# Deferred transposes of the early Q and K tiles in the layer-1 QKV projection, with rotating staging slots and a borrowed tile for the first modulation weights

A Trainium2 kernel in Tile, reviewed for correctness before it was run.

## The reference

~~~python
import jax, jax.numpy as jnp
from jax import lax
import numpy as np
D_MODEL = 1024
BATCH = 1
SEQ = 1024
DEPTH = 2
GRID_W = 64
CTX_LEN = 256
N_MIXERS = 4
Q_BLOCK = 128
ROPE_THETA = 10000.0
NORM_EPS = 1e-6
CONV_WIDTH = 31
CONV_PAD = CONV_WIDTH // 2
GQA_HEADS = 16
GQA_KV_HEADS = 4
GQA_GROUP = GQA_HEADS // GQA_KV_HEADS
GQA_HEAD_DIM = D_MODEL // GQA_HEADS
POOL_WINDOWS = (2, 4, 8, 16)
POOL_GROUP = D_MODEL // len(POOL_WINDOWS)
MLA_HEADS = 16
MLA_NOPE = 64
MLA_ROPE = 32
MLA_V = 64
MLA_QK = MLA_NOPE + MLA_ROPE
MLA_Q_LORA = 768
MLA_KV_LORA = 256
D_FF = 4 * D_MODEL
N_CONV = (DEPTH + 3) // N_MIXERS
N_GQA = (DEPTH + 2) // N_MIXERS
N_POOL = (DEPTH + 1) // N_MIXERS
N_MLA = DEPTH // N_MIXERS
kernel_name = 'hybrid_interleaved_dit_ctx_prefix'
def rms_norm(x, g):
    xf = x.astype(jnp.float32)
    y = xf * lax.rsqrt(jnp.mean(xf * xf, axis=-1, keepdims=True) + NORM_EPS)
    return (y * g.astype(jnp.float32)).astype(x.dtype)
def layer_norm(x, g, b):
    xf = x.astype(jnp.float32)
    mu = jnp.mean(xf, axis=-1, keepdims=True)
    var = jnp.mean(jnp.square(xf - mu), axis=-1, keepdims=True)
    y = (xf - mu) * lax.rsqrt(var + NORM_EPS)
    return (y * g.astype(jnp.float32) + b.astype(jnp.float32)).astype(x.dtype)
def modulate(h, shift, scale):
    return h * (1 + scale[..., None, :]) + shift[..., None, :]
def axial_tables(row, col, rot_dim):
    quarter = rot_dim // 4
    inv = ROPE_THETA ** (-jnp.arange(quarter, dtype=jnp.float32) / quarter)
    ang_r = row[:, None] * inv
    ang_c = col[:, None] * inv
    return (jnp.cos(ang_r), jnp.sin(ang_r), jnp.cos(ang_c), jnp.sin(ang_c))
def _rotate(v, cos, sin):
    a, b = jnp.split(v, 2, axis=-1)
    cos = cos.astype(v.dtype)
    sin = sin.astype(v.dtype)
    return jnp.concatenate([a * cos - b * sin, b * cos + a * sin], axis=-1)
def apply_axial_rope(x, tables):
    cr, sr, cc, sc = tables
    xr, xc = jnp.split(x, 2, axis=-1)
    return jnp.concatenate([_rotate(xr, cr, sr), _rotate(xc, cc, sc)], axis=-1)
def softmax_attend(q, k, v):
    s = jnp.einsum('bkgqd,bkld->bkgql', q, k).astype(jnp.float32) * (q.shape[-1] ** -0.5)
    p = jax.nn.softmax(s, axis=-1).astype(v.dtype)
    return jnp.einsum('bkgql,bkld->bkgqd', p, v)
def blocked_attend(q, k, v):
    b, kh, g, t, dq = q.shape
    nb = t // Q_BLOCK
    qb = q.reshape(b, kh, g, nb, Q_BLOCK, dq).transpose(3, 0, 1, 2, 4, 5)
    out = lax.map(lambda qq: softmax_attend(qq, k, v), qb)
    return out.transpose(1, 2, 3, 0, 4, 5).reshape(b, kh, g, t, v.shape[-1])
def merge_heads(o):
    b, kh, g, t, dv = o.shape
    return o.transpose(0, 3, 1, 2, 4).reshape(b, t, kh * g * dv)
def conv_module(h, w_pw1, w_dw, b_dw, ln_g, ln_b, w_pw2):
    u = h @ w_pw1
    a, gate = jnp.split(u, 2, axis=-1)
    u = a * jax.nn.sigmoid(gate)
    u = lax.conv_general_dilated(
        u, w_dw[:, None, :].astype(u.dtype), window_strides=(1,),
        padding=[(CONV_PAD, CONV_PAD)], dimension_numbers=('NWC', 'WIO', 'NWC'),
        feature_group_count=D_MODEL) + b_dw
    u = jax.nn.silu(layer_norm(u, ln_g, ln_b))
    return u @ w_pw2
def gqa_project(h, w_qkv, q_norm, k_norm):
    b, t, _ = h.shape
    nq = GQA_HEADS * GQA_HEAD_DIM
    nk = GQA_KV_HEADS * GQA_HEAD_DIM
    qkv = h @ w_qkv
    q = qkv[..., :nq].reshape(b, t, GQA_KV_HEADS, GQA_GROUP, GQA_HEAD_DIM).transpose(0, 2, 3, 1, 4)
    k = qkv[..., nq:nq + nk].reshape(b, t, GQA_KV_HEADS, GQA_HEAD_DIM).transpose(0, 2, 1, 3)
    v = qkv[..., nq + nk:].reshape(b, t, GQA_KV_HEADS, GQA_HEAD_DIM).transpose(0, 2, 1, 3)
    return rms_norm(q, q_norm), rms_norm(k, k_norm), v
def gqa_mixer(hl, hc, w_qkv, q_norm, k_norm, w_o, tables, with_ctx):
    ql, kl, vl = gqa_project(hl, w_qkv, q_norm, k_norm)
    qc, kc, vc = gqa_project(hc, w_qkv, q_norm, k_norm)
    ql = apply_axial_rope(ql, tables)
    kl = apply_axial_rope(kl, tables)
    k_all = jnp.concatenate([kc, kl], axis=2)
    v_all = jnp.concatenate([vc, vl], axis=2)
    ol = merge_heads(blocked_attend(ql, k_all, v_all)) @ w_o
    oc = merge_heads(softmax_attend(qc, kc, vc)) @ w_o if with_ctx else None
    return ol, oc
def pool_mixer(h, w_pool, scale):
    b, t, _ = h.shape
    hf = h.astype(jnp.float32)
    cs = jnp.concatenate([jnp.zeros((b, 1, D_MODEL), jnp.float32), jnp.cumsum(hf, axis=1)], axis=1)
    pos = jnp.arange(t)
    outs = []
    for g, w in enumerate(POOL_WINDOWS):
        lo = jnp.clip(pos - w // 2, 0, t)
        hi = jnp.clip(pos + w - w // 2, 0, t)
        csg = cs[..., g * POOL_GROUP:(g + 1) * POOL_GROUP]
        win = jnp.take(csg, hi, axis=1) - jnp.take(csg, lo, axis=1)
        cnt = (hi - lo).astype(jnp.float32)[:, None]
        outs.append(win / cnt - hf[..., g * POOL_GROUP:(g + 1) * POOL_GROUP])
    p = jnp.stack(outs, axis=2).astype(h.dtype)
    y = jnp.einsum('btgc,gcd->btgd', p, w_pool).reshape(b, t, D_MODEL)
    return y * scale
def mla_project(h, w_dq, q_lora_norm, w_uq, w_dkv, kv_lora_norm, w_ukv, q_norm, k_norm):
    b, t, _ = h.shape
    cq = rms_norm(h @ w_dq, q_lora_norm)
    q = (cq @ w_uq).reshape(b, t, MLA_HEADS, MLA_QK).transpose(0, 2, 1, 3)
    dkv = h @ w_dkv
    ckv = rms_norm(dkv[..., :MLA_KV_LORA], kv_lora_norm)
    k_rope = dkv[..., MLA_KV_LORA:]
    kv = (ckv @ w_ukv).reshape(b, t, MLA_HEADS, MLA_NOPE + MLA_V).transpose(0, 2, 1, 3)
    k_nope, v = kv[..., :MLA_NOPE], kv[..., MLA_NOPE:]
    k = jnp.concatenate([k_nope, jnp.broadcast_to(k_rope[:, None], (b, MLA_HEADS, t, MLA_ROPE))], axis=-1)
    return rms_norm(q, q_norm), rms_norm(k, k_norm), v
def rope_tail(x, tables):
    return jnp.concatenate([x[..., :MLA_NOPE], apply_axial_rope(x[..., MLA_NOPE:], tables)], axis=-1)
def mla_mixer(hl, hc, w_dq, q_lora_norm, w_uq, w_dkv, kv_lora_norm, w_ukv, q_norm, k_norm, w_o,
              tables, with_ctx):
    args = (w_dq, q_lora_norm, w_uq, w_dkv, kv_lora_norm, w_ukv, q_norm, k_norm)
    ql, kl, vl = mla_project(hl, *args)
    qc, kc, vc = mla_project(hc, *args)
    ql = rope_tail(ql, tables)[:, :, None]
    kl = rope_tail(kl, tables)
    k_all = jnp.concatenate([kc, kl], axis=2)
    v_all = jnp.concatenate([vc, vl], axis=2)
    ol = merge_heads(blocked_attend(ql, k_all, v_all)) @ w_o
    oc = merge_heads(softmax_attend(qc[:, :, None], kc, vc)) @ w_o if with_ctx else None
    return ol, oc
def sq_relu_mlp(h, w1, w2):
    return jnp.square(jax.nn.relu(h @ w1)) @ w2
def setup_inputs(seed: int = 0) -> dict:
    key = jax.random.key(seed)
    ks = jax.random.split(key, 31)
    f32 = jnp.float32
    def nrm(k, shape, scale):
        return jax.random.normal(k, shape, f32) * scale
    def gain(k, shape):
        return 1.0 + 0.05 * jax.random.normal(k, shape, f32)
    d = D_MODEL
    return {
        'x': nrm(ks[0], (BATCH, SEQ, d), 1.0),
        'c': nrm(ks[1], (BATCH, d), 1.0),
        'ctx': nrm(ks[2], (BATCH, CTX_LEN, d), 1.0),
        'c_ctx': nrm(ks[3], (d,), 1.0),
        'norm1_g': gain(ks[4], (DEPTH, d)),
        'norm2_g': gain(ks[5], (DEPTH, d)),
        'w_mod': nrm(ks[6], (DEPTH, d, 6 * d), 0.5 * d ** -0.5),
        'b_mod': nrm(ks[7], (DEPTH, 6 * d), 0.02),
        'w_ff1': nrm(ks[8], (DEPTH, d, D_FF), d ** -0.5),
        'w_ff2': nrm(ks[9], (DEPTH, D_FF, d), D_FF ** -0.5),
        'conv_w_pw1': nrm(ks[10], (N_CONV, d, 2 * d), d ** -0.5),
        'conv_w_dw': nrm(ks[11], (N_CONV, CONV_WIDTH, d), CONV_WIDTH ** -0.5),
        'conv_b_dw': nrm(ks[12], (N_CONV, d), 0.02),
        'conv_ln_g': gain(ks[13], (N_CONV, d)),
        'conv_ln_b': nrm(ks[14], (N_CONV, d), 0.02),
        'conv_w_pw2': nrm(ks[15], (N_CONV, d, d), d ** -0.5),
        'gqa_w_qkv': nrm(ks[16], (N_GQA, d, (GQA_HEADS + 2 * GQA_KV_HEADS) * GQA_HEAD_DIM), d ** -0.5),
        'gqa_q_norm': gain(ks[17], (N_GQA, GQA_HEAD_DIM)),
        'gqa_k_norm': gain(ks[18], (N_GQA, GQA_HEAD_DIM)),
        'gqa_w_o': nrm(ks[19], (N_GQA, GQA_HEADS * GQA_HEAD_DIM, d), (GQA_HEADS * GQA_HEAD_DIM) ** -0.5),
        'pool_w': nrm(ks[20], (N_POOL, len(POOL_WINDOWS), POOL_GROUP, POOL_GROUP), POOL_GROUP ** -0.5),
        'pool_scale': gain(ks[21], (N_POOL, d)),
        'mla_w_dq': nrm(ks[22], (N_MLA, d, MLA_Q_LORA), d ** -0.5),
        'mla_q_lora_norm': gain(ks[23], (N_MLA, MLA_Q_LORA)),
        'mla_w_uq': nrm(ks[24], (N_MLA, MLA_Q_LORA, MLA_HEADS * MLA_QK), MLA_Q_LORA ** -0.5),
        'mla_w_dkv': nrm(ks[25], (N_MLA, d, MLA_KV_LORA + MLA_ROPE), d ** -0.5),
        'mla_kv_lora_norm': gain(ks[26], (N_MLA, MLA_KV_LORA)),
        'mla_w_ukv': nrm(ks[27], (N_MLA, MLA_KV_LORA, MLA_HEADS * (MLA_NOPE + MLA_V)), MLA_KV_LORA ** -0.5),
        'mla_q_norm': gain(ks[28], (N_MLA, MLA_QK)),
        'mla_k_norm': gain(ks[29], (N_MLA, MLA_QK)),
        'mla_w_o': nrm(ks[30], (N_MLA, MLA_HEADS * MLA_V, d), (MLA_HEADS * MLA_V) ** -0.5),
    }
def reference(x, c, ctx, c_ctx, norm1_g, norm2_g, w_mod, b_mod, w_ff1, w_ff2,
              conv_w_pw1, conv_w_dw, conv_b_dw, conv_ln_g, conv_ln_b, conv_w_pw2,
              gqa_w_qkv, gqa_q_norm, gqa_k_norm, gqa_w_o, pool_w, pool_scale,
              mla_w_dq, mla_q_lora_norm, mla_w_uq, mla_w_dkv, mla_kv_lora_norm, mla_w_ukv,
              mla_q_norm, mla_k_norm, mla_w_o):
    seq = x.shape[1]
    rows = seq // GRID_W
    row_ids = jnp.repeat(jnp.arange(rows, dtype=jnp.float32), GRID_W)
    col_ids = jnp.tile(jnp.arange(GRID_W, dtype=jnp.float32), rows)
    tab_gqa = axial_tables(row_ids, col_ids, GQA_HEAD_DIM)
    tab_mla = axial_tables(row_ids, col_ids, MLA_ROPE)
    sc = jax.nn.silu(c)
    scc = jax.nn.silu(c_ctx)
    xl, xc = x, ctx
    for i in range(DEPTH):
        m = i % N_MIXERS
        j = i // N_MIXERS
        with_ctx = i < DEPTH - 1
        mod_l = jnp.split(sc @ w_mod[i] + b_mod[i], 6, axis=-1)
        mod_c = jnp.split(scc @ w_mod[i] + b_mod[i], 6, axis=-1)
        hl = modulate(rms_norm(xl, norm1_g[i]), mod_l[0], mod_l[1])
        hc = modulate(rms_norm(xc, norm1_g[i]), mod_c[0], mod_c[1])
        if m == 0:
            cargs = (conv_w_pw1[j], conv_w_dw[j], conv_b_dw[j], conv_ln_g[j], conv_ln_b[j], conv_w_pw2[j])
            ol = conv_module(hl, *cargs)
            oc = conv_module(hc, *cargs) if with_ctx else None
        elif m == 1:
            ol, oc = gqa_mixer(hl, hc, gqa_w_qkv[j], gqa_q_norm[j], gqa_k_norm[j], gqa_w_o[j],
                               tab_gqa, with_ctx)
        elif m == 2:
            ol = pool_mixer(hl, pool_w[j], pool_scale[j])
            oc = pool_mixer(hc, pool_w[j], pool_scale[j]) if with_ctx else None
        else:
            ol, oc = mla_mixer(hl, hc, mla_w_dq[j], mla_q_lora_norm[j], mla_w_uq[j], mla_w_dkv[j],
                               mla_kv_lora_norm[j], mla_w_ukv[j], mla_q_norm[j], mla_k_norm[j],
                               mla_w_o[j], tab_mla, with_ctx)
        xl = xl + mod_l[2][:, None, :] * ol
        if with_ctx:
            xc = xc + mod_c[2] * oc
        hl = modulate(rms_norm(xl, norm2_g[i]), mod_l[3], mod_l[4])
        xl = xl + mod_l[5][:, None, :] * sq_relu_mlp(hl, w_ff1[i], w_ff2[i])
        if with_ctx:
            hc = modulate(rms_norm(xc, norm2_g[i]), mod_c[3], mod_c[4])
            xc = xc + mod_c[5] * sq_relu_mlp(hc, w_ff1[i], w_ff2[i])
    return xl
_drawn_inputs = setup_inputs
def setup_inputs(seed=0):
    import zlib
    import numpy as np
    out = dict(_drawn_inputs(seed))
    spreads = {}
    factors = {'ctx': 8.0,
     'c_ctx': 2.8,
     'norm1_g': 5.306,
     'conv_b_dw': 8.0,
     'conv_ln_g': 4.895,
     'conv_ln_b': 8.0,
     'gqa_q_norm': 8.0,
     'gqa_k_norm': 8.0}
    for name, (base, spread) in spreads.items():
        noise = np.random.default_rng([zlib.crc32(name.encode()), seed]).standard_normal(out[name].shape)
        drawn = base * np.exp(spread * noise) if base else spread * noise
        out[name] = __import__('jax').numpy.asarray(drawn.astype(out[name].dtype))
    for name, factor in factors.items():
        out[name] = (out[name] * factor).astype(out[name].dtype)
    return out
~~~

## The kernel before

This version passed the check below.

Parts that the change does not touch are left out, as marked.

~~~python
import math
from contextlib import ExitStack
from itertools import chain
import numpy as np
import concourse.bass as bass
import concourse.tile as tile
from concourse import mybir
from concourse.masks import make_identity
F32 = mybir.dt.float32
F32R = mybir.dt.float32r
BF16 = mybir.dt.bfloat16
AF = mybir.ActivationFunctionType
ALU = mybir.AluOpType
AX = mybir.AxisListType
PSUM = bass.MemoryType.PSUM
DRAM = bass.MemoryType.DRAM
P = 128
D = 1024
KT = D // P
SEQ = 1024
CTX = 256
TOK = SEQ + CTX
NF = 32
TAPS = 31
HALO = TAPS
HEADS = 16
KVH = 4
GRP = HEADS // KVH
HD = 64
EPS = 1e-6
PW = [[(0, 432)], [(432, 608), (1024, 1280)], [(608, 1024)]]
OB = [[(0, 416)], [(416, 592), (1024, 1280)], [(592, 1024)]]
BW = 432
UW = 494
UPOS = [[31], [31, 222], [31]]
CVN = [432, 464, 432]
CVP = [[(16, 0, 416)], [(0, 0, 176), (207, 176, 256)], [(0, 0, 432)]]
def size(blk):
    return sum(e - s for s, e in blk)
def segs_of(blk):
    out, a = [], 0
    for s, e in blk:
        out.append((a, e - s, int(s >= SEQ)))
        a += e - s
    return out
VEC = {}
# ... lines 47 to 50 left out
NVEC = _off
B = [4.0, 3.64, 3.4, 3.6, 0.41]
AHEAD = [80, 60, 130]
UHP = 100
SPL = [8, 9, 10, 11]
MQ = 0.73
G3 = [4.2, 4.2, 4.2, 4.2]
FRONT0, FRONT = 2, 4
HCC = [5, 1, 3, 6, 5]
IDLE = 0.875
MGS = ((0, 3), (3, 2), (5, 3))
ND = ((), (1, 3, 5, 7), (0, 1, 2, 3, 4, 5, 6, 7))
N2D, AD = [1, 1], [1, 0]
CP, N2P, AP = [0, 1, 0], [1, 1], [0, 0]
QE = {'A': [0], 'D': [0, 2, 3], 'C': [3]}
LT = ['x', 'x', 's']
DEF = 2
DS = [8, 12]
NCS = [2, 9, 0, 0, 0]
MXC = [0, 0, 0, 2, 2, 2, 3, 2, 2, 5, 4, 1, 0, 2, 2, 2, 3, 3, 3, 3]
LAG = 5
PT = ['rawm', 'sc', 'qs', 'raw', 'raw', 'raw']
MX0, MXS = 4, 38
HM, HS = 2, [1]
LM, LN, L0, L1 = 4, 2, 2, 38
WL = [0, 1, 2, 3, 4, 5, 6, 7]
PRE = [15, 30]
BUFS = {"w8": 5, "raw": 3, "rawm": 1, "xu": 3, "hl": 2, "hb": 1, "tmp": 5, "acc": 3, "sc": 1, "qs": 1, "ks": 1,
        "vt": 1, "sb": 1, "cc": 1, "m3": 2, "halo": 1, "v4": 1, "r4s": 1, "r4y": 1, "pc": 10, "p1": 1}
KEEP = ("w8", "raw", "xu", "tmp", "acc", "v4", "r4s", "r4y")
NP = NF // 2
CP2 = 4
NPRO = 8
AH1, AH2 = 150, 200
OPS = ("B11", "B21", "T1", "T3", "T2", "B22", "T4")
class Kern:
    def __init__(self, ctx, tc, A, out):
        self.ctx, self.tc, self.nc, self.A, self.out = ctx, tc, tc.nc, A, out
        self.bg = []
        self.credit = 0.0
    def pump(self, budget):
        self.credit = min(self.credit + budget, 8.0)
        while self.credit > 0 and self.bg:
            for g in list(self.bg):
                try:
                    v = next(g)
                except StopIteration:
                    self.bg.remove(g)
                    break
                if v is not None:
                    self.credit -= v
                    break
            else:
                return
    def drain(self, g):
        while g in self.bg:
            self.pump(8.0)
    def need(self, *keys):
        for k in keys:
            while k not in self.mdone:
                next(self.modq)
    def run(self, g):
        for _ in g:
            pass
    def t(self, tag, shape, name, dt=F32):
        return (self.sb if tag in KEEP else self.so).tile(shape, dt, tag=tag, name=name, bufs=BUFS.get(tag, 2))
    def ps(self, tag, name):
        return self.pp.tile([P, 512], F32, tag=tag, name=name, bufs={"mm": 4, "cv": 2}.get(tag, 1))
# ... lines 119 to 126 left out
    def parts(self, name):
        t = self.t("hl", [P, 2, KT, BW], name, F32R)
        return self.halves(t[:, 0], t[:, 1])
    def unit(self, src, eng=None):
        nc = self.nc
        cols = lambda ts: lambda c, n=1: ts[c * len(ts) // 8][:, c * P % (1024 // len(ts)):][:, :n * P]
        with self.tc.high_priority(self.ahead):
            raw = self.t("raw", [P, 1024], "raw")
            nc.sync.dma_start(out=raw, in_=src)
            self.nu += 1
            if self.six and self.nu % 6 == 0:
                parts = [[self.t(t, [P, 1024 // len(ts)], "wx", F32R) for t in ts] for ts in self.six]
            else:
                w = self.t("w8", [P, 2, 1024], "wsp", F32R)
                parts = [[w[:, 0]], [w[:, 1]]]
            hi, lo = [cols(ts) for ts in parts]
            n = 8 // len(parts[0])
            for c in range(0, 8, n):
                nc.scalar.activation(hi(c, n), raw[:, c * P:(c + n) * P], AF.Copy)
            n = 8 // len(parts[1])
            for c in range(0, 8, n):
                (eng or nc.gpsimd).tensor_tensor(lo(c, n), raw[:, c * P:(c + n) * P], hi(c, n).bitcast(F32), ALU.subtract)
        return hi, lo
    def mm3(self, ps, pairs, first=True, last=True):
        n = len(pairs)
        for i, ((wh, wl), (ah, al)) in enumerate(pairs):
            for t in range(3):
                self.nc.tensor.matmul(ps, lhsT=(wh, wl, wh)[t], rhs=(ah, ah, al)[t], start=first and i == t == 0,
                                      stop=last and i == n - 1 and t == 2)
    def kpairs(self, w, a, N):
        return [((w[0](k), w[1](k)), (a[0](k)[:, :N], a[1](k)[:, :N])) for k in range(KT)]
    def small_rstd(self, v, tag):
        nc = self.nc
        sh = list(v.shape)
        w = sh[0]
        s = self.t(tag + "s", [P] + sh[1:], "rs_s")[:w]
        y = self.t(tag + "y", [P] + sh[1:], "rs_y")[:w]
        nc.scalar.activation(s, v, AF.Sqrt)
        nc.vector.reciprocal(y, s)
        nc.vector.tensor_tensor(s, v, y, ALU.mult)
        nc.vector.scalar_tensor_tensor(s, s, -0.5, y, ALU.mult, ALU.mult)
        nc.vector.scalar_tensor_tensor(y, s, 1.5, y, ALU.add, ALU.mult)
        return y
    def rstd_spread(self, acc, N, box):
        nc = self.nc
        r = yield from self.rstd_col(acc, N)
        yield from self.spread(r, N, box)
    def rstd_col(self, acc, N):
# ... lines 175 to 185 left out
    def spread(self, r, N, box):
# ... lines 187 to 194 left out
        nc.tensor.matmul(rb[:, :N], lhsT=self.ones[:w, :], rhs=dg[:w, :N], start=True, stop=True)
        box.append(rb)
        yield 0.5
    def sumsq(self, get, N, box, pl=False):
# ... lines 199 to 209 left out
        nc.vector.tensor_tensor(acc[0][:, :N], acc[0][:, :N], acc[1][:, :N], ALU.add)
        box.append(acc[0])
        yield G3[3]
    def modnorm(self, get, N, segs, G, S, dsts, inplace=False, dve_lo=(), wait=None, acc=None, pl=None):
        nc = self.nc
        box = []
        if acc is None:
            yield from self.sumsq(get, N, box, not dve_lo if pl is None else pl)
            acc = box[0]
        yield from self.rstd_spread(acc, N, box)
# ... lines 220 to 226 left out
        for dst, d0, dn in dsts:
            for k in range(KT):
                src = get(k)[:, d0:d0 + dn]
                if not inplace:
                    x = self.t("tmp", [P, 512], "xr")
                    nc.vector.tensor_tensor(x[:, :dn], rb[:, d0:d0 + dn], src, ALU.mult)
                    src = x[:, :dn]
                t = self.t("tmp", [P, 512], "t")
                for o, hi in ((t[:, :dn], 0), (dst[0](k)[:, :dn], 1)):
                    for a, n, c in segs:
                        a, e = max(a, d0) - d0, min(a + n, d0 + dn) - d0
                        if a < e:
                            nc.scalar.activation(o[:, a:e], src[:, a:e], AF.Identity, bias=S[c][:, k:k + 1],
# ... lines 240 to 253 left out
    def mods(self, i1, chunks, cond, dst):
        nc = self.nc
        sc = self.t("sc", [P, D], "sc")
        nc.sync.dma_start(out=sc, in_=self.A[cond].broadcast_to([P, D]))
        nc.scalar.activation(sc, sc, AF.Silu)
        units = [(j, u, z) for j in chunks for u in range(8) for z in range(2)]
        def load(i):
            j, u, z = units[i]
            raw = self.t(("ks", "vt", "sb")[i % 3], [P, 512], "rawh")
            nc.sync.dma_start(out=raw, in_=self.A["wmod1"][j * 8 + u, :, z * 512:z * 512 + 512])
            return raw
        raws = [load(0), load(1)]
        for i, (j, u, z) in enumerate(units):
            if i + 2 < len(units):
                raws.append(load(i + 2))
            if u == z == 0:
                part = self.t("mp", [P, 2, 8], "mp")
            raw = raws.pop(0)
            nc.vector.tensor_tensor_reduce(raw, raw, sc[:, z * 512:z * 512 + 512], 1.0, 0.0, ALU.mult, ALU.add,
                                           accum_out=part[:, z, u:u + 1])
            yield MQ
            if u == 7 and z:
                nc.vector.tensor_tensor(part[:, 0], part[:, 0], part[:, 1], ALU.add)
                self.mod_done(i1, j, dst, part[:, 0])
                self.mdone.add((i1, cond, j))
                yield 0.2
    def pe_mods(self, chunks, tag):
        nc = self.nc
        rows = [self.ps("mm", "row") for _ in chunks]
        for kk in range(4):
            for i, c in enumerate(chunks):
                if c in SPL:
                    w = self.unit(self.A["wmod0"][c, kk])
                    for z in range(2):
                        k = 2 * kk + z
                        for y in range(2):
                            nc.tensor.matmul(rows[i][0:4, :], lhsT=self.cp[:, k], rhs=w[y](4 * z, 4), start=k == y == 0,
                                             stop=k == KT - 1 and y == 1)
                    yield
                    continue
                raw = self.t(tag, [P, 2, 512], "rawp")
                nc.sync.dma_start(out=raw, in_=self.A["wmod0"][c, kk].rearrange("p (k n) -> p k n", k=2))
                for z in range(2):
                    k = 2 * kk + z
                    nc.tensor.matmul(rows[i][0:2, :], lhsT=self.cc[:, k], rhs=raw[:, z], start=k == 0, stop=k == KT - 1)
                yield
        rs = []
        for i, c in enumerate(chunks):
            r = self.t("tmp", [P, 512], "mrow")
            n = 4 if c in SPL else 2
            if i % 2:
                nc.vector.tensor_copy(r[0:n], rows[i][0:n])
            else:
                nc.scalar.activation(r[0:n], rows[i][0:n], AF.Copy)
            rs.append(r)
        yield
        for i, c in enumerate(chunks):
            n = 4 if c in SPL else 2
            if i % 2 == 0:
# ... lines 313 to 315 left out
            if i % 2 and n == 4:
# ... lines 317 to 321 left out
                self.mdone.add((0, c // 2))
            elif i % 2:
                for q, dst in enumerate((self.m0, self.c0)):
                    self.mod_done(0, c // 2, dst, tp[:, :, q])
                self.mdone.add((0, c // 2))
    def mlp(self, i, X, h, N, segs, gates, budget, hook=None, done=None, eng=None, off=False, each=None,
            idle=lambda c: False):
        nc = self.nc
        CH = 4
        for c in range(NF // CH):
            hT = []
            for f in range(c * CH, c * CH + CH):
# ... lines 334 to 342 left out
                nc.vector.tensor_tensor(ht[:, 1, :N], s[:, :N], ht[:, 0, :N].bitcast(F32), ALU.subtract)
                hT.append(ht)
                self.pump(budget)
                if each:
# ... lines 347 to 349 left out
            for m2, mn in MGS:
# ... lines 351 to 356 left out
                for z in range(mn):
                    m = m2 + z
                    if off and z % 2:
# ... lines 360 to 362 left out
                        nc.gpsimd.tensor_tensor(X[:, m, :N], X[:, m, :N], y[:, :N], ALU.add)
                    for a, n, cc in segs if not (off and z % 2) else []:
                        nc.vector.scalar_tensor_tensor(X[:, m, a:a + n], pss[z][:, a:a + n], gates[cc][:, m:m + 1],
                                                       X[:, m, a:a + n], ALU.mult, ALU.add)
# ... lines 367 to 369 left out
            if hook:
                hook(c)
    def xu(self, name, width=BW):
        return self.t("xu", [P, KT * 512], name)[:, :KT * width].rearrange("p (k n) -> p k n", k=KT)
    def load_x(self, name, blk, parts=1, x=None):
# ... lines 375 to 383 left out
    def norm1_block(self, b, **kw):
# ... lines 385 to 387 left out
        N = size(PW[b])
# ... lines 389 to 391 left out
    def pw1(self, b, budget, after=None, each=None):
        nc = self.nc
        N = size(PW[b])
# ... lines 395 to 428 left out
    def conv_block(self, b):
        nc = self.nc
        N = CVN[b]
# ... lines 432 to 462 left out
        V = lambda k: u[:, k, off + 30:off + 30 + N]
        NS = -(-N // 4) * 4
        VS = lambda k: u[:, k, off + 30:off + 30 + NS]
# ... lines 466 to 485 left out
    def pw2(self, b, budget=0.0):
        nc = self.nc
        N = size(OB[b])
        if b == 2:
            self.X2 = self.xu("X2", 512)
            X = self.load_x("X", OB[b], x=self.X2[:, :, 80:512])
        else:
            X = self.load_x("X", OB[b])
# ... lines 494 to 504 left out
    def norm2_block(self, b, **kw):
        N = size(OB[b])
        X = self.X[b]
# ... lines 508 to 512 left out
    def layer0(self):
# ... lines 514 to 522 left out
        nc.vector.tensor_tensor(self.cp[:, :, 2:4], self.cc, self.cp[:, :, 0:2].bitcast(F32), ALU.subtract)
        fm = self.pe_mods((0, 1, 2, 3), "raw")
        for _ in range(16):
            next(fm)
# ... lines 527 to 539 left out
        def mid(ct):
            if ct == FRONT0:
                self.drain(conv[0])
                self.bg.append(conv[1])
            if ct == FRONT:
                self.run(pm)
# ... lines 546 to 549 left out
        self.drain(n2[-1])
        self.bg.append(conv[2])
        def hook(b, c):
            if b < 2 and c == HCC[0]:
# ... lines 554 to 556 left out
                self.bg.insert(0, n2[b])
            if b == 0 and c == 7:
                self.six = (("qs",), ("rawm",))
                self.bg.append(self.modq)
            if b == 2 and c == 1:
                self.drain(self.modq)
                self.six = (("sc",), ("rawm",))
            if b < 2 and c == 7:
                self.drain(n2[b])
            if b == 2 and c == 0:
                nc.sync.dma_start(out=self.X2[:, :, 0:80], in_=self.xs[1][:, :, 96:176])
            if b == 2 and c == HCC[1]:
                self.need((1, "cctx", 0))
                self.qkv_setup()
                n2["A"] = self.qkv_norm("A", [(0, 384)], pl=AP[0], dve_lo=ND[AD[0]])
                self.bg.insert(0, n2["A"])
            if b == 2 and c == HCC[2]:
                self.drain(n2["A"])
                self.run(self.qkv_mm(["A"], (0, 1, 2)))
                n2["D"] = self.qkv_norm("D", [(384, 512), (1024, 1280)], pl=AP[1], dve_lo=ND[AD[1]])
                self.bg.insert(0, n2["D"])
            if b == 2 and c == HCC[3]:
                self.nmx = 12
            if b == 2 and c == HCC[4]:
                self.drain(n2["D"])
                self.dq = self.qkv_mm(["D"], (1,))
                self.mx = self.first_maxima()
                next(self.mx)
        self.dq = iter(())
        self.mx = iter(())
        self.nmx = 0
        def each():
            next(self.dq, None)
            for _ in range(2):
                if self.nmx:
                    self.nmx -= 1
                    next(self.mx)
# ... lines 594 to 599 left out
        for b in range(3):
            self.mlp(0, self.X[b], self.h2[b], size(OB[b]), segs_of(OB[b]),
                     [self.col(self.m0, 5), self.col(self.c0, 5)], B[3], lambda c, b=b: hook(b, c),
                     lambda m, b=b: done(b, m), off=b < 2, each=each,
                     idle=lambda c, b=b: b + c / 8 >= IDLE and self.modq not in self.bg)
        next(sq)
        self.six = None
        self.run(self.dq)
        while self.bg:
            self.pump(8.0)
        hC = [self.parts("hC%d" % i) for i in range(2)]
        self.hq["C1"], self.hq["C2"] = (hC[0], [(512, 768)]), (hC[1], [(768, 1024)])
        nC = self.modnorm(lambda k: self.X2[:, k], 512, [(0, 512, 0)], [self.col(self.m1, 1)],
                          [self.col(self.m1, 0)], [(hC[0], 0, 256), (hC[1], 256, 256)], dve_lo=(1, 3, 5, 7),
                          acc=box[0])
        self.run(self.qkv_mm(["D"], (2,)))
        next(nC)
        for i, _ in enumerate(self.qkv_mm(["D"], (0,))):
            for _ in range(NCS[i]):
                next(nC)
        for _ in range(self.nmx):
            next(self.mx)
        next(self.mx)
        self.run(nC)
        self.first_operands()
        for i, _ in enumerate(self.qkv_mm(["C1", "C2"], (0, 1, 2), True)):
            for _ in range(MXC[i] if i < len(MXC) else 0):
                next(self.mx, None)
        self.run(self.mx)
    def first_maxima(self):
        nc = self.nc
        t = self.mxt = self.t("xu", [P, KT * 512], "mx", F32R)
        K = self.KA[0] = t[:, 0:TOK]
        Q = self.QA[0] = t[:, TOK:TOK + GRP * 512].rearrange("p (h t) -> p h t", h=GRP)
        m3 = self.t("m3", [P, 4, GRP, 3], "m3")
        for keys, qs, sc in (([(0, 384)], (0, 384), [((0, 1, 2), 0, 384, 0)]),
                             ([(384, 512), (1024, 1280)], (384, 512), [((3,), 0, 384, 0), ((0, 1, 2, 3), 384, 384, 1)]),
                             ([(512, 1024)], None, [((0, 1, 2, 3), 768, 512, 2)])):
            a = sc[-1][1]
            for k, e in keys:
                nc.sync.dma_start(out=K[:, a:a + e - k].bitcast(F32), in_=self.kt[0, :, k:e])
                a += e - k
            if qs:
                src = self.qt[0:GRP, 0:HD, qs[0]:qs[1]].rearrange("h p t -> p h t")
                nc.sync.dma_start(out=Q[0:HD, :, qs[0]:qs[1]].bitcast(F32), in_=src)
                nc.sync.dma_start(out=Q[HD:P, :, qs[0]:qs[1]].bitcast(F32), in_=src)
            else:
                nc.sync.dma_start(out=self.V0[:, 6:10, 64:192].bitcast(F32), in_=self.vs[:, 4:8, 0])
                nc.scalar.activation(self.KB[0][0:HD, 768:TOK], K[0:HD, 768:TOK].bitcast(F32), AF.Copy)
            yield
            for qts, k, n, c in sc:
                for qt in qts:
                    for j in range(GRP):
                        s = self.psx("s")
                        nc.tensor.matmul(s[:, :n], lhsT=Q[:, j, qt * P:(qt + 1) * P], rhs=K[:, k:k + n],
                                         start=True, stop=True)
                        nc.vector.reduce_max(m3[:, qt, j, c:c + 1], s[:, :n], axis=AX.X)
                        yield
        self.M = self.t("ks", [P, 4, GRP, 32], "M")
        nc.gpsimd.memset(self.M, 0.0)
        self.max_row(m3, self.QB[0])
    def max_row(self, m3, QB):
        nc = self.nc
        nc.vector.reduce_max(self.M[:, :, :, 0], m3, axis=AX.X)
        tp = self.psx("tpm").rearrange("p (a b) -> p a b", a=4)
        for qt in range(4):
            nc.tensor.transpose(tp[:, qt], self.M[:, qt].rearrange("p a b -> p (a b)"), self.ident)
        for j in range(GRP):
            nc.scalar.activation(QB[HD:HD + 1, j], tp[32 * j:32 * j + 1].rearrange("p a b -> p (a b)"),
# ... lines 669 to 672 left out
    def first_operands(self):
        nc = self.nc
        KB = self.KB[0] = self.hb[:, 0:TOK]
# ... lines 676 to 683 left out
        for z in range(2):
            self.QB[z] = qb[:, z]
            nc.gpsimd.memset(qb[HD:P, z].bitcast(F32), 0.0)
        nc.sync.dma_start(out=self.QB[0][0:HD].bitcast(F32), in_=self.qt[0:GRP, HD:P, 0:512].rearrange("h p t -> p h t"))
        nc.gpsimd.memset(self.sel, 0.0)
        for z in range(2):
            for y in range(2):
                r = 64 * z + 32 * y
                nc.gpsimd.memset(self.sel[r:r + 1, z, 64 * y:64 * y + 64], 1.0)
    def load_xs(self, dst, blk, ks=slice(0, KT)):
        a = 0
        for s, e in blk:
# ... lines 696 to 704 left out
    def qkv_setup(self):
# ... lines 706 to 719 left out
        self.hq = {}
    def qtile(self, tag):
        h = 8 if tag == "qs" else 4
        return self.t(tag, [P, h, P], tag)
    def head_norm(self, ps, nh, late, tag="tmp"):
        nc = self.nc
        W = nh * HD
# ... lines 727 to 741 left out
    def head_parts(self, kn, nh, gain, rope, dst, late, o=None, t2=None):
        nc = self.nc
        W = nh * HD
# ... lines 745 to 749 left out
        else:
            C, S = rope
            if t2 is None:
                t2 = self.t("acc" if late else "tmp", [P, 512], "t2")
            nc.gpsimd.tensor_tensor(h3(o), h3(kn), C.unsqueeze(1).broadcast_to([P, nh, HD]), ALU.mult)
            v5 = lambda t: t[:, :W].rearrange("p (h r a d) -> p h r a d", h=nh, r=2, a=2)
            S4 = S.rearrange("p (r a d) -> p r a d", r=2, a=2)
            for a in range(2):
                nc.vector.tensor_tensor(v5(t2)[:, :, :, a], v5(kn)[:, :, :, 1 - a],
                                        S4[:, :, a].unsqueeze(1).broadcast_to([P, nh, 2, 16]), ALU.mult)
            (nc.gpsimd if "a" in late else nc.vector).tensor_tensor(o[:, :W], o[:, :W], t2[:, :W], ALU.add)
        nc.scalar.activation(dst[:, :, 0:HD].bitcast(F32R), h3(o), AF.Copy)
        (nc.gpsimd if "l" in late else nc.vector).tensor_tensor(dst[:, :, HD:P].bitcast(F32R), h3(o), dst[:, :, 0:HD],
                                                                ALU.subtract)
    def transpose_out(self, src, nh, dram, base, t0):
        nc = self.nc
        for q in range(0, nh, 4):
            tp = self.ps("cv", "tp").rearrange("p (a b) -> p a b", a=4)
            for z in range(4):
                nc.tensor.transpose(tp[:, z], src[:, q + z], self.ident)
            sb = self.qtile("sb")
            nc.scalar.activation(sb, tp, AF.Copy)
            nc.sync.dma_start(out=dram[base + q:base + q + 4, :, t0:t0 + P].rearrange("h p t -> p h t"), in_=sb)
    def qkv_norm(self, name, blk, **kw):
        N = size(blk)
# ... lines 775 to 778 left out
        yield from self.modnorm(lambda k: x[:, k, :N], N, segs_of(blk),
                                [self.col(self.m1, 1), self.col(self.c1, 1)],
                                [self.col(self.m1, 0), self.col(self.c1, 0)], [(h, 0, N)], inplace=True, **kw)
    def qkv_mm(self, names, gs, late=False):
        nc = self.nc
        toks = []
# ... lines 785 to 788 left out
        for g in gs:
            tiles = [x for x in toks if g == 0 or x[2] < SEQ]
            n = len(tiles)
            pss = [self.ps("mm", "pa") for _ in tiles]
            w = {}
            if late and g == 0:
                steps = [(range(n // 2), (k,)) for k in range(3)] + [((i,), (3,)) for i in range(n // 2)]
                steps += [(range(n // 2, n), (0, 1))] + [((i,), (2, 3)) for i in range(n // 2, n)]
            else:
                steps = [(range(n), (k,)) for k in range(2)] + [((i,), (2, 3)) for i in range(n)]
            for ts, kks in steps:
                for kk in kks:
                    if kk not in w:
                        w[kk] = self.unit(self.A["qkv"][g * 4 + kk], nc.vector if kk in QE[names[0][0]] else None)
                    for i in ts:
                        h, a, t = tiles[i]
                        tk = slice(a, a + P)
                        self.mm3(pss[i], [((h[0](2 * kk + z)[:, tk], h[1](2 * kk + z)[:, tk]),
                                           tuple(x(4 * z, 4) for x in w[kk])) for z in range(2)],
                                 first=kk == 0, last=kk == 3)
                for i in ts:
                    if kks[-1] == 3:
                        self.qkv_post(pss[i], g, tiles[i][2], late, late and g == 2 and i >= n - DEF)
                yield
    def qkv_post(self, ps, g, t, late, defer=False):
        nc = self.nc
        gt = t // P
        late = LT[g] if late else ""
        kn = self.head_norm(ps, 8 if g else KVH, late, "acc" if defer else "tmp")
        if g == 0:
            ks = self.qtile("ks")
            self.head_parts(kn, KVH, self.gk, (self.Ck[:, gt], self.Sk[:, gt]) if t < SEQ else None, ks, late)
            vt = self.qtile("vt")
            vps = ps[:, 256:512].rearrange("p (h d) -> p h d", h=KVH)
            nc.scalar.activation(vt[:, :, 0:HD].bitcast(F32R), vps, AF.Copy)
            nc.vector.tensor_tensor(vt[:, :, HD:P].bitcast(F32R), vps, vt[:, :, 0:HD], ALU.subtract)
            nc.sync.dma_start(out=self.vs[:, gt], in_=vt)
            self.transpose_out(ks, KVH, self.kt, 0, t)
            return
        def rest():
            o = t2 = None
            if defer:
                w = self.t("w8", [P, 2048], "qd")
                qs, o, t2 = w[:, 0:1024].rearrange("p (h d) -> p h d", h=8), w[:, 1024:1536], w[:, 1536:2048]
            elif self.nq % 2 or not late:
                qs = self.qtile("qs")
            else:
                qs = self.t("rawm", [P, 8, P], "qs")
            self.head_parts(kn, 8, None, (self.Cq[:, gt], self.Sq[:, gt]), qs, late, o, t2)
            self.transpose_out(qs, 8, self.qt, (g - 1) * 8, t)
        self.nq += 1
        if defer:
            self.deferred.append(rest)
        else:
            rest()
    def attention(self):
        nc = self.nc
        NK = TOK // P
        self.ahead = AHEAD[1]
        KA, KB, QA, QB = self.KA, self.KB, self.QA, self.QB
        H = [self.t("hl", [P, 2 * KT * BW], "H%d" % i, F32R) for i in range(2)]
        for h in range(1, KVH):
            KA[h] = H[0][:, (h - 1) * 2 * TOK:(h - 1) * 2 * TOK + TOK]
            KB[h] = H[0][:, (2 * h - 1) * TOK:2 * h * TOK] if h < 3 else H[1][:, 4992:4992 + TOK]
        vt = lambda t, a, n: t[:, a:a + n * 192].rearrange("p (t d) -> p t d", t=n)
        V = [[(0, self.V0)], [(0, vt(H[1], 0, 10))], [(0, vt(H[1], 1920, 10))],
             [(0, vt(H[1], 3840, 6)), (6, vt(self.mxt, 3328, 4))]]
        QA[1] = self.t("w8", [P, GRP, 512], "QA1", F32R)
        SG = self.t("vt", [P, 512], "SG")
        def vcols(g, kt, a):
            s, t = [x for x in V[g] if x[0] <= kt][-1]
            return t[:, kt - s, a:a + P]
        def load_q(n):
            blk, g = order[n]
            t = slice(blk * 512, blk * 512 + 512)
            src = self.qt[g * GRP:(g + 1) * GRP, :, t].rearrange("h p t -> p h t")
            nc.sync.dma_start(out=QA[n % 2][0:HD].bitcast(F32), in_=src[0:HD])
            nc.sync.dma_start(out=QA[n % 2][HD:P].bitcast(F32), in_=src[0:HD])
            nc.sync.dma_start(out=QB[n % 2][0:HD].bitcast(F32), in_=src[HD:P])
        def load_kv():
            for h in range(1, KVH):
                nc.sync.dma_start(out=KA[h].bitcast(F32), in_=self.kt[h])
                yield
                self.ones_row(KB[h])
                nc.sync.dma_start(out=KB[h][0:HD].bitcast(F32), in_=self.kt[h, 0:HD])
                yield
                for s, t in V[h]:
# ... lines 876 to 879 left out
        def maxima(n):
            g = order[n][1]
            m3 = self.t("m3", [P, 4, GRP, 3], "m3")
            for qt in range(4):
                for j in range(GRP):
                    for c, (k, w) in enumerate(((0, 512), (512, 512), (1024, 256))):
                        s = self.psx("s")
                        nc.tensor.matmul(s[:, :w], lhsT=QA[n % 2][:, j, qt * P:(qt + 1) * P], rhs=KA[g][:, k:k + w],
                                         start=True, stop=True)
                        nc.vector.reduce_max(m3[:, qt, j, c:c + 1], s[:, :w], axis=AX.X)
                        yield
            self.max_row(m3, QB[n % 2])
            yield
        def wo(blk, at):
# ... lines 894 to 915 left out
            except StopIteration as e:
                state["r0"] = e.value
        def stage1(g, j, kt, n, u):
            s = self.ps("cv", "sT")
            kc = slice(kt * P, (kt + 1) * P)
# ... lines 921 to 932 left out
            return p
        def stage2(g, kt, p, O):
            a, z = kt == 0, kt == NK - 1
            nc.tensor.matmul(O[0], lhsT=vcols(g, kt, 64), rhs=p[:, 0], start=a, stop=z)
# ... lines 937 to 985 left out
        for n, (blk, g) in enumerate(order):
# ... lines 987 to 991 left out
            for j in range(GRP):
                O = [self.ps("mm", "O%d" % y) for y in range(2)]
# ... lines 994 to 1020 left out
        return state["at"], pre, state["r0"]
    def prod(self, ps, w, b, first):
        for k in range(4):
            ah, al = b(k)
# ... lines 1025 to 1029 left out
    def mlp1(self, at, pre, r0):
        nc = self.nc
        self.ahead, self.six, self.wide = AHEAD[2], None, True
        X = [self.t("xu", [P, KT, 512], "X%d" % i) for i in range(2)]
# ... lines 1034 to 1037 left out
        G, S = self.col(self.m1, 4), self.col(self.m1, 3)
        U = {}
# ... lines 1040 to 1214 left out
    def ff2(self, X):
        nc = self.nc
        A = [self.t("xu", [P, 8, 512], "sums%d" % i) for i in range(3)]
        view = lambda i: A[i // 8][:, i % 8]
        a11, a12, a21, aU, a57 = [[view(4 * i + m) for m in range(4)] for i in range(5)]
        S = A[2][:, 4:8].rearrange("p i n -> p (i n)")
        g = self.col(self.m1, 5)
        NC = NP // CP2
# ... lines 1223 to 1242 left out
        V, G = nc.vector, nc.gpsimd
        for c in range(NC):
# ... lines 1245 to 1250 left out
            for what, y, first in ending if last else order:
                with self.tc.high_priority(AH2):
# ... lines 1253 to 1272 left out
                    if c == NC - 2 and what in blocks:
                        _, blk, r = blocks[what]
                        for m in range(4):
                            xs.append(self.t("tmp", [P, 512], "x"))
                            nc.sync.dma_start(out=xs[m], in_=self.xs2[blk][:, r + m])
                B = lambda k: (tu[k // 2][:, 0, k % 2 * 512:k % 2 * 512 + 512], tu[k // 2][:, 1, k % 2 * 512:k % 2 * 512 + 512])
                for m in range(4):
                    if first:
                        banks[y, m] = bank(m, y, "b")
                    b = banks[y, m]
                    W = [lambda k, z=z: wu[m // 2][:, z, m % 2 * 512 + k * P:m % 2 * 512 + k * P + P] for z in range(2)]
                    self.prod(b, W, B, first)
                    gate = lambda r: g[:, r + m:r + m + 1]
                    if what == "B11":
                        add(aU[m], b, c)
                        if last:
                            V.scalar_tensor_tensor(a12[m], aU[m], gate(0), a12[m], ALU.mult, ALU.add)
                    elif what == "T2":
                        add(aU[m], b, 1)
                    elif what == "T1":
                        if last:
                            V.scalar_tensor_tensor(a57[m], b, gate(4), a57[m], ALU.mult, ALU.add)
# ... lines 1295 to 1308 left out
    def build(self):
        nc, tc, ctx = self.nc, self.tc, self.ctx
        const = ctx.enter_context(tc.tile_pool(name="const", bufs=1))
        dr = ctx.enter_context(tc.tile_pool(name="scratch", bufs=1, space=DRAM))
        self.vec = const.tile([P, NVEC], F32, name="vec")
        nc.sync.dma_start(out=self.vec, in_=self.A["vec"])
        self.ident = const.tile([P, P], F32, name="ident")
        make_identity(nc, self.ident)
        self.ones = const.tile([P, P], F32, name="ones")
        nc.vector.memset(self.ones, 1.0)
        self.onesd = const.tile([P, P], F32, name="onesd")
        nc.vector.memset(self.onesd, 1.0 / D)
        self.nlg = const.tile([P, KT], F32, name="nlg")
        lg = VEC["lng"][0]
        nc.vector.tensor_scalar(self.nlg, self.vec[:, lg:lg + KT], -1.0, None, ALU.mult)
        self.m0 = const.tile([P, 48], F32, name="m0")
        self.c0 = const.tile([P, 48], F32, name="c0")
        self.m1 = const.tile([P, 48], F32, name="m1")
        self.c1 = const.tile([P, 16], F32, name="c1")
        self.half = const.tile([P, P], F32R, name="half")
        nc.vector.memset(self.half[:, HD:P].bitcast(F32), 0.0)
        nc.vector.memset(self.half[:, 0:HD].bitcast(F32), 1.0)
        self.cp = const.tile([P, KT, 4], F32R, name="cp")
        self.xs = [dr.tile([P, KT, size(b)], F32, name="xs%d" % i) for i, b in enumerate(OB)]
        self.xs2 = [dr.tile([P, KT, 512], F32, name="xs2_%d" % i) for i in range(2)]
        self.hs = dr.tile([P, KT, 512], F32, name="hs")
        self.hd = dr.tile([len(OPS), P, NP, 512], F32, name="hd")
        self.p1d = dr.tile([P, NPRO, 512], F32, name="p1d")
        self.kt = dr.tile([KVH, P, TOK], F32, name="kt")
        self.qt = dr.tile([HEADS, P, SEQ], F32, name="qt")
        self.vs = dr.tile([P, TOK // P, KVH, P], F32, name="vs")
        self.sb = ctx.enter_context(tc.tile_pool(name="sb", bufs=1))
        old = tc.tile_pool(name="so", bufs=1)
        self.so = old.__enter__()
        self.pp = ctx.enter_context(tc.tile_pool(name="ps", bufs=1, space=PSUM))
        self.halo = self.t("halo", [P, KT, HALO], "halo")
        self.hb = self.t("hb", [P, 8 * BW], "hb", F32R)
        self.modq = None
        self.np = self.nx = self.nu = self.nq = 0
        self.deferred = []
        self.six, self.wide, self.ahead = (("sc",), ("qs",)), False, AHEAD[0]
        self.KA, self.KB, self.QA, self.QB = {}, {}, {}, {}
        self.layer0()
        args = self.attention()
        old.__exit__(None, None, None)
        self.so = ctx.enter_context(tc.tile_pool(name="sn", bufs=1))
        self.mlp1(*args)
def layout(i):
    f = lambda n: np.asarray(i[n])
    c = np.ascontiguousarray
    d = {}
    x = np.concatenate([f("x")[0], f("ctx")[0]], 0)
    d["x"] = c(x.T.reshape(KT, P, TOK).transpose(1, 0, 2))
    d["c"] = c(f("c").reshape(1, D))
    d["cctx"] = c(f("c_ctx").reshape(1, D))
    d["ccol"] = c(np.stack([f("c").reshape(KT, P).T, f("c_ctx").reshape(KT, P).T], 2))
    d["wmod0"] = c(f("w_mod")[0].reshape(4, 2, P, 12, 512).transpose(3, 0, 2, 1, 4).reshape(12, 4, P, 1024))
    d["wmod1"] = c(f("w_mod")[1].T.reshape(48, P, D))
    w = f("conv_w_pw1")[0].reshape(KT, P, 2, KT, P)
# ... lines 1368 to 1394 left out
def kernel(**inputs):
# ... lines 1396 to 1399 left out
    A = {n: nc.dram_tensor("in_" + n, a.shape, mybir.dt.from_np(a.dtype), kind="ExternalInput").ap()
         for n, a in arrays.items()}
    out = nc.dram_tensor("out", (P, KT, SEQ), F32, kind="ExternalOutput").ap()
# ... lines 1403 to 1408 left out
~~~

## The change

The change keeps TensorE from waiting on the Vector and Scalar work that prepares each head tile. For the early QKV tiles the transpose and store is put on a queue and issued some tens of matmuls later, from inside `mm3`. Two existing one-buffer tags, "qs" and "sc", take turns as staging. Separately, the first six modulation-weight loads go into the idle "hl" tile so that they need not queue for the three "raw" buffers.

~~~diff
--- before.py
+++ after.py
@@ -68,8 +68,9 @@
 DS = [8, 12]
 NCS = [2, 9, 0, 0, 0]
 MXC = [0, 0, 0, 2, 2, 2, 3, 2, 2, 5, 4, 1, 0, 2, 2, 2, 3, 3, 3, 3]
 LAG = 5
+TLAG = [30, 24]
 PT = ['rawm', 'sc', 'qs', 'raw', 'raw', 'raw']
 MX0, MXS = 4, 38
 HM, HS = 2, [1]
 LM, LN, L0, L1 = 4, 2, 2, 38
@@ -152,8 +153,20 @@
         for i, ((wh, wl), (ah, al)) in enumerate(pairs):
             for t in range(3):
                 self.nc.tensor.matmul(ps, lhsT=(wh, wl, wh)[t], rhs=(ah, ah, al)[t], start=first and i == t == 0,
                                       stop=last and i == n - 1 and t == 2)
+        self.nmm += 3 * n
+        while self.tq and self.tq[0][0] <= self.nmm:
+            self.tq.pop(0)[2]()
+    def later(self, tag, f):
+        self.tdue = max(self.nmm + TLAG[0], self.tdue + TLAG[1])
+        self.tq.append((self.tdue, tag, f))
+    def slot(self):
+        tag = ("qs", "sc")[self.nslot % 2]
+        self.nslot += 1
+        while any(x[1] == tag for x in self.tq):
+            self.tq.pop(0)[2]()
+        return tag
     def kpairs(self, w, a, N):
         return [((w[0](k), w[1](k)), (a[0](k)[:, :N], a[1](k)[:, :N])) for k in range(KT)]
     def small_rstd(self, v, tag):
         nc = self.nc
@@ -279,8 +292,9 @@
                 yield 0.2
     def pe_mods(self, chunks, tag):
         nc = self.nc
         rows = [self.ps("mm", "row") for _ in chunks]
+        first = tag == "raw"
         for kk in range(4):
             for i, c in enumerate(chunks):
                 if c in SPL:
                     w = self.unit(self.A["wmod0"][c, kk])
@@ -290,9 +304,14 @@
                             nc.tensor.matmul(rows[i][0:4, :], lhsT=self.cp[:, k], rhs=w[y](4 * z, 4), start=k == y == 0,
                                              stop=k == KT - 1 and y == 1)
                     yield
                     continue
-                raw = self.t(tag, [P, 2, 512], "rawp")
+                if first and i + 4 * kk < 6:
+                    if i == kk == 0:
+                        early = self.t("hl", [P, 2 * KT * BW], "early")
+                    raw = early[:, 1024 * (i + 4 * kk):][:, :1024].rearrange("p (k n) -> p k n", k=2)
+                else:
+                    raw = self.t(tag, [P, 2, 512], "rawp")
                 nc.sync.dma_start(out=raw, in_=self.A["wmod0"][c, kk].rearrange("p (k n) -> p k n", k=2))
                 for z in range(2):
                     k = 2 * kk + z
                     nc.tensor.matmul(rows[i][0:2, :], lhsT=self.cc[:, k], rhs=raw[:, z], start=k == 0, stop=k == KT - 1)
@@ -571,8 +590,9 @@
                 n2["A"] = self.qkv_norm("A", [(0, 384)], pl=AP[0], dve_lo=ND[AD[0]])
                 self.bg.insert(0, n2["A"])
             if b == 2 and c == HCC[2]:
                 self.drain(n2["A"])
+                self.six = None
                 self.run(self.qkv_mm(["A"], (0, 1, 2)))
                 n2["D"] = self.qkv_norm("D", [(384, 512), (1024, 1280)], pl=AP[1], dve_lo=ND[AD[1]])
                 self.bg.insert(0, n2["D"])
             if b == 2 and c == HCC[3]:
@@ -620,8 +640,10 @@
         for _ in range(self.nmx):
             next(self.mx)
         next(self.mx)
         self.run(nC)
+        while self.tq:
+            self.tq.pop(0)[2]()
         self.first_operands()
         for i, _ in enumerate(self.qkv_mm(["C1", "C2"], (0, 1, 2), True)):
             for _ in range(MXC[i] if i < len(MXC) else 0):
                 next(self.mx, None)
@@ -815,28 +837,40 @@
         gt = t // P
         late = LT[g] if late else ""
         kn = self.head_norm(ps, 8 if g else KVH, late, "acc" if defer else "tmp")
         if g == 0:
-            ks = self.qtile("ks")
+            tag = "ks" if late else self.slot()
+            ks = self.t(tag, [P, 4 if late else 8, P], "ks")[:, 0:4]
             self.head_parts(kn, KVH, self.gk, (self.Ck[:, gt], self.Sk[:, gt]) if t < SEQ else None, ks, late)
             vt = self.qtile("vt")
             vps = ps[:, 256:512].rearrange("p (h d) -> p h d", h=KVH)
             nc.scalar.activation(vt[:, :, 0:HD].bitcast(F32R), vps, AF.Copy)
             nc.vector.tensor_tensor(vt[:, :, HD:P].bitcast(F32R), vps, vt[:, :, 0:HD], ALU.subtract)
             nc.sync.dma_start(out=self.vs[:, gt], in_=vt)
-            self.transpose_out(ks, KVH, self.kt, 0, t)
+            out = lambda: self.transpose_out(ks, KVH, self.kt, 0, t)
+            if late:
+                out()
+            else:
+                self.later(tag, out)
             return
         def rest():
             o = t2 = None
             if defer:
                 w = self.t("w8", [P, 2048], "qd")
                 qs, o, t2 = w[:, 0:1024].rearrange("p (h d) -> p h d", h=8), w[:, 1024:1536], w[:, 1536:2048]
-            elif self.nq % 2 or not late:
+            elif not late:
+                tag = self.slot()
+                qs = self.t(tag, [P, 8, P], "qs")
+            elif self.nq % 2:
                 qs = self.qtile("qs")
             else:
                 qs = self.t("rawm", [P, 8, P], "qs")
             self.head_parts(kn, 8, None, (self.Cq[:, gt], self.Sq[:, gt]), qs, late, o, t2)
-            self.transpose_out(qs, 8, self.qt, (g - 1) * 8, t)
+            out = lambda: self.transpose_out(qs, 8, self.qt, (g - 1) * 8, t)
+            if late:
+                out()
+            else:
+                self.later(tag, out)
         self.nq += 1
         if defer:
             self.deferred.append(rest)
         else:
@@ -1345,8 +1379,9 @@
         self.hb = self.t("hb", [P, 8 * BW], "hb", F32R)
         self.modq = None
         self.np = self.nx = self.nu = self.nq = 0
         self.deferred = []
+        self.tq, self.tdue, self.nmm, self.nslot = [], 0, 0, 0
         self.six, self.wide, self.ahead = (("sc",), ("qs",)), False, AHEAD[0]
         self.KA, self.KB, self.QA, self.QB = {}, {}, {}, {}
         self.layer0()
         args = self.attention()
~~~

## The check

The check is the build for the chip, then a run in the instruction-level simulator with its race detector on. The run must end, and the outputs must be finite and agree with the reference within bounds. The ways it can end:

A. it passes
B. a data race: two accesses to the same memory (SBUF, PSUM or DRAM) that nothing orders, a PSUM bank conflict among them
C. a semaphore race: a wait that different increments can meet, or an increment or clear that is not ordered with a wait and can change what the wait sees
D. deadlock or hang: instructions wait on each other for ever, whether the build finds the cycle, the simulator stops, or the run times out
E. NaN or inf turns up in an output or on the way
F. wrong values: finite, but they differ from the reference by more than the check allows
G. a read of memory that was never written or still holds another tile's data, or an access out of bounds
H. the build refuses the kernel: no space, an operand or instruction that the hardware rules do not allow, or a check of the builder such as low-precision accumulation
I. the chip stops the program with an error

## The review, before the run

**Early modulation loads.** `early` holds 2·8·432 = 6912 columns. The six pieces end at 6144, so nothing overlaps.
- With four chunks, `i + 4 * kk < 6` selects 0 to 5, and the allocation at `i == kk == 0` comes first.
- None of chunks 0 to 3 is in `SPL`, so that allocation is reached.
- "hl" has two slots. `early` is released by its last matmul, and the norm tiles can follow. Safe.

**Staging tags.** "sc" and "qs" both hold 1024 fp32, as does `[P, 8, P]`; `ks` takes `[:, 0:4]`.
- `slot()` issues every queued transpose on a tag before that tag gets a new tile. No reader is therefore emitted after its slot's next owner.
- `self.six = None` comes before the A projection, so `unit` stops taking "sc".
- `drain(self.modq)` at c == 1 has already ended the `mods` use of "sc". Safe.

**PSUM and reentrancy.** A callback writes "cv" banks, not the "mm" accumulation that is open. It does not call `mm3`. The queue fields are set before `layer0`. Nothing visible suggests a slot cycle.

**Block A against its reader.** Each `mm3` in `qkv_mm` adds 6 to `nmm`. Nine posts are queued with lag 30 and spacing 24. Counting from zero, A ends at 216 with only the last two entries queued, due at 246 and 270. Both belong to g == 2, heads 8 to 15. The first `next(self.mx)` at c == 5 reads `kt[0, :, 0:384]` and heads 0 to 3, all already stored. Safe.

**Block D against its reader: the least trusted place.** The stores to `self.kt` used to be emitted inside `qkv_post`. Now `self.later(tag, out)` emits them only from a later `mm3`, from `slot()`, or from the new drain. DRAM dependencies follow the order in which the code emits accesses, so the position of each reader decides.

After the mlp the code runs `self.qkv_mm(["D"], (0,))` over tiles 384, 1024 and 1152. Counting from the start of that call:
- The first two steps reach 36 matmuls.
- Tile 384 is posted at 48, due no earlier than 78.
- Tile 1024 is posted at 60, due no earlier than 102.
- Tile 1152 is posted at 72, due no earlier than 126. Its `slot()` call needs the tag of tile 384 and so forces that transpose out.

The generator ends at 72 with tiles 1024 and 1152 still queued. No `mm3` follows; the maxima call `nc.tensor.matmul` directly.

`self.nmx` covers the twelve yields of the first maxima set (3 query tiles × 4 heads). The bare `next(self.mx)` after that loop therefore enters the second set, with keys `[(384, 512), (1024, 1280)]`. It emits `nc.sync.dma_start(out=K[:, a:a + e - k].bitcast(F32), in_=self.kt[0, :, k:e])`.

For 1024:1280 the load sits in program order before any write of that part of `kt`. The added `while self.tq:` loop stands below both `next(self.mx)` and `self.run(nC)`. It comes before `first_operands`, but it is too late for this load.

Tile has no earlier writer to wait for. At most it makes the later stores wait for the load, so the order is fixed but reversed, which is not a race.

All 256 context columns of head-group 0 land in `K[:, 512:768]` from never-written scratch, which the simulator fills with NaN. They feed `reduce_max` into `m3`, and `KA[0]` in attention is the same tile. If the simulator does not stop on the read itself, NaN reaches the scores and the output. The query load for 384:512 is safe: its transpose was queued by the earlier D g == 1 pass and has been issued by then.

**Numerics.** The arithmetic is unchanged; only the emission order differs.

Chances: A 4%, B 3%, C 1%, D 4%, E 32%, F 4%, G 49%, H 2%, I 1%.

Forecast: G

## The result

The version produced NaN or inf.

~~~text
NonfiniteError: kt_89 has 32768 nan elements, 100%
~~~

## The repair

A later version passed the same check. Against the failing version:

~~~diff
--- before.py
+++ after.py
@@ -151,21 +151,21 @@
     def mm3(self, ps, pairs, first=True, last=True):
         n = len(pairs)
         for i, ((wh, wl), (ah, al)) in enumerate(pairs):
             for t in range(3):
                 self.nc.tensor.matmul(ps, lhsT=(wh, wl, wh)[t], rhs=(ah, ah, al)[t], start=first and i == t == 0,
                                       stop=last and i == n - 1 and t == 2)
         self.nmm += 3 * n
         while self.tq and self.tq[0][0] <= self.nmm:
             self.tq.pop(0)[2]()
-    def later(self, tag, f):
+    def later(self, tag, g, f):
         self.tdue = max(self.nmm + TLAG[0], self.tdue + TLAG[1])
-        self.tq.append((self.tdue, tag, f))
+        self.tq.append((self.tdue, tag, f, g))
     def slot(self):
         tag = ("qs", "sc")[self.nslot % 2]
         self.nslot += 1
         while any(x[1] == tag for x in self.tq):
             self.tq.pop(0)[2]()
         return tag
     def kpairs(self, w, a, N):
         return [((w[0](k), w[1](k)), (a[0](k)[:, :N], a[1](k)[:, :N])) for k in range(KT)]
     def small_rstd(self, v, tag):
@@ -652,18 +652,20 @@
         nc = self.nc
         t = self.mxt = self.t("xu", [P, KT * 512], "mx", F32R)
         K = self.KA[0] = t[:, 0:TOK]
         Q = self.QA[0] = t[:, TOK:TOK + GRP * 512].rearrange("p (h t) -> p h t", h=GRP)
         m3 = self.t("m3", [P, 4, GRP, 3], "m3")
         for keys, qs, sc in (([(0, 384)], (0, 384), [((0, 1, 2), 0, 384, 0)]),
                              ([(384, 512), (1024, 1280)], (384, 512), [((3,), 0, 384, 0), ((0, 1, 2, 3), 384, 384, 1)]),
                              ([(512, 1024)], None, [((0, 1, 2, 3), 768, 512, 2)])):
             a = sc[-1][1]
+            while any(x[3] < 2 for x in self.tq):
+                self.tq.pop(0)[2]()
             for k, e in keys:
                 nc.sync.dma_start(out=K[:, a:a + e - k].bitcast(F32), in_=self.kt[0, :, k:e])
                 a += e - k
             if qs:
                 src = self.qt[0:GRP, 0:HD, qs[0]:qs[1]].rearrange("h p t -> p h t")
                 nc.sync.dma_start(out=Q[0:HD, :, qs[0]:qs[1]].bitcast(F32), in_=src)
                 nc.sync.dma_start(out=Q[HD:P, :, qs[0]:qs[1]].bitcast(F32), in_=src)
             else:
                 nc.sync.dma_start(out=self.V0[:, 6:10, 64:192].bitcast(F32), in_=self.vs[:, 4:8, 0])
@@ -844,38 +846,38 @@
             vt = self.qtile("vt")
             vps = ps[:, 256:512].rearrange("p (h d) -> p h d", h=KVH)
             nc.scalar.activation(vt[:, :, 0:HD].bitcast(F32R), vps, AF.Copy)
             nc.vector.tensor_tensor(vt[:, :, HD:P].bitcast(F32R), vps, vt[:, :, 0:HD], ALU.subtract)
             nc.sync.dma_start(out=self.vs[:, gt], in_=vt)
             out = lambda: self.transpose_out(ks, KVH, self.kt, 0, t)
             if late:
                 out()
             else:
-                self.later(tag, out)
+                self.later(tag, g, out)
             return
         def rest():
             o = t2 = None
             if defer:
                 w = self.t("w8", [P, 2048], "qd")
                 qs, o, t2 = w[:, 0:1024].rearrange("p (h d) -> p h d", h=8), w[:, 1024:1536], w[:, 1536:2048]
             elif not late:
                 tag = self.slot()
                 qs = self.t(tag, [P, 8, P], "qs")
             elif self.nq % 2:
                 qs = self.qtile("qs")
             else:
                 qs = self.t("rawm", [P, 8, P], "qs")
             self.head_parts(kn, 8, None, (self.Cq[:, gt], self.Sq[:, gt]), qs, late, o, t2)
             out = lambda: self.transpose_out(qs, 8, self.qt, (g - 1) * 8, t)
             if late:
                 out()
             else:
-                self.later(tag, out)
+                self.later(tag, g, out)
         self.nq += 1
         if defer:
             self.deferred.append(rest)
         else:
             rest()
     def attention(self):
         nc = self.nc
         NK = TOK // P
         self.ahead = AHEAD[1]
~~~

## Which parts matter

Each of these was run through the same check:

- only the part of the repair at lines 661 to 661 (from `for k, e in keys:`) of the failing version: was refused by the build ("IndexError: tuple index out of range /   line 1388, in build: self.layer0() /   line 642, in layer0: next(self.mx)")
- the repair without its part at lines 661 to 661 (from `for k, e in keys:`) of the failing version: produced NaN or inf, as before

## Why

**The fault.** For the early tiles, the change turned the stores of K into a queue. In `qkv_post`, `self.transpose_out(ks, KVH, self.kt, 0, t)` became `self.later(tag, out)` when `late` is empty. A queued transpose is emitted only from a later `mm3`, from `slot()`, or from the new loop `while self.tq:` in `layer0`. The loads of `self.kt` in `first_maxima` stayed where they were and did not look at the queue.

**Order of emission.** `qkv_mm(["D"], (0,))` handles tiles 384, 1024 and 1152, and each `mm3` there adds 6 to `nmm`. Count from the start of that call.
- Two rounds over three tiles give 36. The tiles are then posted at 48, 60 and 72.
- Their due counts are at least 78, 102 and 126, so none is reached by `nmm`.
- There are two staging tags. The `slot()` call for tile 1152 needs the tag of tile 384 and forces that transpose out. Tiles 1024 and 1152 stay queued.

Next come the rest of the twelve `nmx` steps, which finish the first maxima set. The bare `next(self.mx)` then enters the set with keys `[(384, 512), (1024, 1280)]`. It emits the load `in_=self.kt[0, :, k:e]` for 1024:1280 before any store to those columns. The `while self.tq:` loop comes two statements later.

**The message.** 128 partitions × 256 columns is 32768 elements. The other loads of `self.kt` in `first_maxima` have 49152, 16384 and 65536. All elements are NaN because both context tiles were unwritten and the simulator fills unwritten memory with NaN. Tile had no earlier writer to make the load wait for.

**The repair.** The loop `while any(x[3] < 2 for x in self.tq):` before the loads emits the pending K and low Q transposes first. Tile then sees the store before the load. This is a cure, because the data is really produced before it is read.

The run of parts agrees.
- Without the part at line 661, the NaN stays. The new `g` argument and the fourth tuple field therefore change nothing alone.
- With only that part, the build stops with "IndexError: tuple index out of range", because the failing version's entries have three fields. The trace names line 642, which is the bare `next(self.mx)`. `any` can raise only on a non-empty queue, so the queue was empty at the first set's loads and not empty at the second's.

The limit `< 2` does not by itself call for the transposes of `g == 2`. By the count above, the two entries left are both `g == 0`, so the limit spares nothing there. Moving the existing `while self.tq:` loop above the bare `next(self.mx)` should also do (not run).

`early`, `self.six = None`, the staging tags and the values in `TLAG` are not touched by the repair and are in the version that passed.

**Not settled.** The message does not name the load. The match rests on the size and on the parts run.

## On a chip

Harm is likely: the code emits the load of the context keys before their stores, so `KA[0]` would receive whatever bytes the scratch held, and the maxima taken from it could be wrong, finite or not. This rests on the code's order alone; nothing shown says what fresh DRAM scratch holds on a chip, and no chip run is shown.

## The review in hindsight

The review found the cause and chose another letter. The deciding step was the count that leaves tiles 1024 and 1152 queued at 72 matmuls, set against the place of the drain: "it is too late for this load". The message's 32768 elements and the trace at line 642 both bear that out.

The flaw is in the last step. "If the simulator does not stop on the read itself, NaN reaches the scores and the output" treats an unwritten-memory refusal as the first outcome and a NaN as the fallback. The run reported the NaN in `kt_89`, at the scratch tile itself. The review had itself written that the simulator fills never-written scratch with NaN. Such a fill makes the bytes non-finite, so a finiteness check is the likelier first report for a DRAM load. The review gave E 32% and G 49%.

## What to carry to other kernels

When a store to scratch memory is deferred, list every load of that scratch and check that the queued stores to the part it reads are emitted before each one in emission order, not only before the last consumer. Dependencies tracked from emission order cannot make a load wait for a store that has not been emitted yet. Count what is still queued when the producing loop ends, because a lag counted in later work never expires if no such work follows. In this check, a DRAM scratch load that ran ahead of its store was reported as NaN.
